# MoE round loop: clearing the four output accumulator banks and folding them into the residual once per round instead of once per layer

A Trainium2 kernel in raw Bass, reviewed for correctness before it was run.

## The reference

~~~python
import math
import jax, jax.numpy as jnp
from jax import lax
import numpy as np
D_MODEL = 1024
BATCH = 1
SEQ = 256
DEPTH = 2
N_MIXERS = 2
HEAD_DIM = 64
MEM_LEN = 256
MEM_HEADS = 4
MIX_HEADS = D_MODEL // HEAD_DIM - MEM_HEADS
SWA_Q_HEADS = MIX_HEADS
SWA_KV_HEADS = MIX_HEADS // 4
WINDOW = 128
BLOCK = 128
DIFF_HEADS = MIX_HEADS // 2
DIFF_V_DIM = 2 * HEAD_DIM
N_EXPERTS = 64
TOP_K = 8
N_GROUPS = 8
TOPK_GROUPS = 4
EXPERT_HIDDEN = D_MODEL // 4
SHARED_HIDDEN = D_MODEL // 4
ROUTED_SCALE = 2.5
MOE_BLOCK = 256
DN_ALPHA = (2.0 * DEPTH) ** 0.25
DN_BETA = (8.0 * DEPTH) ** -0.25
LN_EPS = 1e-5
NEG = -1e30
kernel_name = 'hybrid_swa_sink_diffattn_memxattn_moe_deepnorm'
def alibi_slopes(n):
    def pow2_slopes(m):
        start = 2.0 ** (-8.0 / m)
        return [start ** (i + 1) for i in range(m)]
    if (n & (n - 1)) == 0:
        s = pow2_slopes(n)
    else:
        c = 2 ** int(math.floor(math.log2(n)))
        s = pow2_slopes(c) + pow2_slopes(2 * c)[0::2][: n - c]
    return jnp.asarray(np.array(s, dtype=np.float32))
def layer_norm(x, g, b):
    xf = x.astype(jnp.float32)
    mu = jnp.mean(xf, axis=-1, keepdims=True)
    var = jnp.mean(jnp.square(xf - mu), axis=-1, keepdims=True)
    y = (xf - mu) * lax.rsqrt(var + LN_EPS) * g.astype(jnp.float32) + b.astype(jnp.float32)
    return y.astype(x.dtype)
def rms_norm(x, g):
    xf = x.astype(jnp.float32)
    y = xf * lax.rsqrt(jnp.mean(jnp.square(xf), axis=-1, keepdims=True) + LN_EPS)
    return (y * g.astype(jnp.float32)).astype(x.dtype)
def swa_sink_attention(q, k, v, sinks, slopes):
    B, S = q.shape[:2]
    nb = S // BLOCK
    g = SWA_Q_HEADS // SWA_KV_HEADS
    qb = q.reshape(B, nb, BLOCK, SWA_KV_HEADS, g, HEAD_DIM)
    kb = k.reshape(B, nb, BLOCK, SWA_KV_HEADS, HEAD_DIM)
    vb = v.reshape(B, nb, BLOCK, SWA_KV_HEADS, HEAD_DIM)
    shift = lambda t: jnp.concatenate([jnp.zeros_like(t[:, :1]), t[:, :-1]], axis=1)
    kk = jnp.concatenate([shift(kb), kb], axis=2)
    vv = jnp.concatenate([shift(vb), vb], axis=2)
    qi = jnp.arange(BLOCK)[:, None]
    kj = jnp.arange(2 * BLOCK)[None, :]
    dist = qi - kj + BLOCK
    kpos = (jnp.arange(nb)[:, None] - 1) * BLOCK + jnp.arange(2 * BLOCK)[None, :]
    valid = ((dist >= 0) & (dist < WINDOW))[None] & (kpos >= 0)[:, None, :]
    s = jnp.einsum('bnqhgd,bnkhd->bnhgqk', qb, kk).astype(jnp.float32) * (HEAD_DIM ** -0.5)
    s = s - slopes.reshape(SWA_KV_HEADS, g)[:, :, None, None] * dist.astype(jnp.float32)
    s = jnp.where(valid[None, :, None, None], s, NEG)
    sink = sinks.astype(jnp.float32).reshape(SWA_KV_HEADS, g)[None, None, :, :, None, None]
    m = jnp.maximum(jnp.max(s, axis=-1, keepdims=True), sink)
    p = jnp.exp(s - m)
    p = p / (jnp.sum(p, axis=-1, keepdims=True) + jnp.exp(sink - m))
    out = jnp.einsum('bnhgqk,bnkhd->bnqhgd', p.astype(v.dtype), vv)
    return out.reshape(B, S, SWA_Q_HEADS * HEAD_DIM)
def diff_attention(q, k, v, lam, slopes):
    B, S = q.shape[:2]
    nb = S // BLOCK
    qblocks = jnp.swapaxes(q.reshape(B, nb, BLOCK, DIFF_HEADS, 2, HEAD_DIM), 0, 1)
    kpos = jnp.arange(S)
    def one_block(args):
        qblk, n = args
        qpos = n * BLOCK + jnp.arange(BLOCK)
        dist = qpos[:, None] - kpos[None, :]
        s = jnp.einsum('bqhcd,bkhcd->bhcqk', qblk, k).astype(jnp.float32) * (HEAD_DIM ** -0.5)
        s = s - slopes[None, :, None, None, None] * dist.astype(jnp.float32)
        s = jnp.where(dist >= 0, s, NEG)
        p = jax.nn.softmax(s, axis=-1)
        a = p[:, :, 0] - lam * p[:, :, 1]
        return jnp.einsum('bhqk,bkhe->bqhe', a.astype(v.dtype), v)
    out = lax.map(one_block, (qblocks, jnp.arange(nb)))
    return jnp.swapaxes(out, 0, 1).reshape(B, S, DIFF_HEADS, DIFF_V_DIM)
def memory_attention(q, mem, w_kv):
    B, S = q.shape[:2]
    kv = mem @ w_kv
    km, vm = jnp.split(kv, 2, axis=-1)
    km = km.reshape(B, MEM_LEN, MEM_HEADS, HEAD_DIM)
    vm = vm.reshape(B, MEM_LEN, MEM_HEADS, HEAD_DIM)
    s = jnp.einsum('bshd,bmhd->bhsm', q, km).astype(jnp.float32) * (HEAD_DIM ** -0.5)
    p = jax.nn.softmax(s, axis=-1)
    out = jnp.einsum('bhsm,bmhd->bshd', p.astype(vm.dtype), vm)
    return out.reshape(B, S, MEM_HEADS * HEAD_DIM)
def moe_ffn(x, w_router, router_bias, w_gate, w_up, w_down, ws_gate, ws_up, ws_down):
    B, S, D = x.shape
    n = B * S
    xt = x.reshape(n, D)
    aff = jax.nn.sigmoid((xt @ w_router).astype(jnp.float32))
    sel = aff + router_bias.astype(jnp.float32)
    per_group = N_EXPERTS // N_GROUPS
    gscore = jnp.sum(lax.top_k(sel.reshape(n, N_GROUPS, per_group), 2)[0], axis=-1)
    gidx = lax.top_k(gscore, TOPK_GROUPS)[1]
    gmask = jnp.sum(jax.nn.one_hot(gidx, N_GROUPS, dtype=jnp.float32), axis=1) > 0
    emask = jnp.repeat(gmask, per_group, axis=1)
    eidx = lax.top_k(jnp.where(emask, sel, -jnp.inf), TOP_K)[1]
    gates = jnp.take_along_axis(aff, eidx, axis=-1)
    gates = gates / jnp.sum(gates, axis=-1, keepdims=True) * ROUTED_SCALE
    nk = n * TOP_K
    flat_e = eidx.reshape(-1)
    flat_t = jnp.repeat(jnp.arange(n, dtype=jnp.int32), TOP_K)
    flat_g = gates.reshape(-1)
    order = jnp.argsort(flat_e)
    se, st, sg = flat_e[order], flat_t[order], flat_g[order]
    counts = jnp.bincount(flat_e, length=N_EXPERTS)
    padded = (counts + MOE_BLOCK - 1) // MOE_BLOCK * MOE_BLOCK
    starts = jnp.cumsum(counts) - counts
    pends = jnp.cumsum(padded)
    pstarts = pends - padded
    dest = pstarts[se] + (jnp.arange(nk) - starts[se])
    n_rows = (nk + N_EXPERTS * (MOE_BLOCK - 1) + MOE_BLOCK - 1) // MOE_BLOCK * MOE_BLOCK
    n_blocks = n_rows // MOE_BLOCK
    row_t = jnp.full((n_rows,), n, jnp.int32).at[dest].set(st)
    row_g = jnp.zeros((n_rows,), jnp.float32).at[dest].set(sg)
    block_e = jnp.clip(jnp.searchsorted(pends, jnp.arange(n_blocks) * MOE_BLOCK, side='right'), 0, N_EXPERTS - 1)
    x_pad = jnp.concatenate([xt, jnp.zeros((1, D), xt.dtype)], axis=0)
    def expert_block(args):
        rows, e = args
        xb = x_pad[rows]
        h = jax.nn.silu(xb @ w_gate[e]) * (xb @ w_up[e])
        return h @ w_down[e]
    yb = lax.map(expert_block, (row_t.reshape(n_blocks, MOE_BLOCK), block_e)).reshape(n_rows, D)
    routed = jax.ops.segment_sum(yb * row_g[:, None].astype(yb.dtype), row_t, num_segments=n + 1)[:n]
    shared = (jax.nn.silu(xt @ ws_gate) * (xt @ ws_up)) @ ws_down
    return (routed + shared).reshape(B, S, D)
def setup_inputs(seed: int = 0) -> dict:
    key = jax.random.key(seed)
    ks = jax.random.split(key, 24)
    D = D_MODEL
    n_a = (DEPTH + 1) // 2
    n_b = DEPTH // 2
    sd = D ** -0.5
    nrm = lambda k, shape, scale: jax.random.normal(k, shape, jnp.float32) * scale
    qa, kva = SWA_Q_HEADS * HEAD_DIM, SWA_KV_HEADS * HEAD_DIM
    qb, vb = DIFF_HEADS * 2 * HEAD_DIM, DIFF_HEADS * DIFF_V_DIM
    mq = MEM_HEADS * HEAD_DIM
    w_in_a = jnp.concatenate([nrm(ks[0], (n_a, D, qa + kva), sd),
                              nrm(ks[1], (n_a, D, kva), sd * DN_BETA),
                              nrm(ks[2], (n_a, D, mq), sd)], axis=-1)
    w_in_b = jnp.concatenate([nrm(ks[3], (n_b, D, 2 * qb), sd),
                              nrm(ks[4], (n_b, D, vb), sd * DN_BETA),
                              nrm(ks[5], (n_b, D, mq), sd)], axis=-1)
    w_mem_kv = jnp.concatenate([nrm(ks[6], (DEPTH, D, mq), sd),
                                nrm(ks[7], (DEPTH, D, mq), sd * DN_BETA)], axis=-1)
    return {
        'x': nrm(ks[8], (BATCH, SEQ, D), 1.0),
        'mem': nrm(ks[9], (BATCH, MEM_LEN, D), 1.0),
        'w_in_a': w_in_a,
        'sinks': nrm(ks[10], (n_a, SWA_Q_HEADS), 0.5),
        'w_in_b': w_in_b,
        'lambda_qk': nrm(ks[11], (n_b, 4, HEAD_DIM), 0.1),
        'subln_g': 1.0 + nrm(ks[12], (n_b, DIFF_V_DIM), 0.02),
        'w_mem_kv': w_mem_kv,
        'w_out': nrm(ks[13], (DEPTH, D, D), sd * DN_BETA),
        'ln_g': 1.0 + nrm(ks[14], (DEPTH, 2, D), 0.02),
        'ln_b': nrm(ks[15], (DEPTH, 2, D), 0.02),
        'w_router': nrm(ks[16], (DEPTH, D, N_EXPERTS), sd),
        'router_bias': nrm(ks[17], (DEPTH, N_EXPERTS), 0.01),
        'w_gate': nrm(ks[18], (DEPTH, N_EXPERTS, D, EXPERT_HIDDEN), sd),
        'w_up': nrm(ks[19], (DEPTH, N_EXPERTS, D, EXPERT_HIDDEN), sd),
        'w_down': nrm(ks[20], (DEPTH, N_EXPERTS, EXPERT_HIDDEN, D), EXPERT_HIDDEN ** -0.5 * DN_BETA),
        'w_shared_gate': nrm(ks[21], (DEPTH, D, SHARED_HIDDEN), sd),
        'w_shared_up': nrm(ks[22], (DEPTH, D, SHARED_HIDDEN), sd),
        'w_shared_down': nrm(ks[23], (DEPTH, SHARED_HIDDEN, D), SHARED_HIDDEN ** -0.5 * DN_BETA),
    }
def reference(x, mem, w_in_a, sinks, w_in_b, lambda_qk, subln_g, w_mem_kv, w_out, ln_g, ln_b,
              w_router, router_bias, w_gate, w_up, w_down, w_shared_gate, w_shared_up, w_shared_down):
    B, S, D = x.shape
    slopes_a = alibi_slopes(SWA_Q_HEADS)
    slopes_b = alibi_slopes(DIFF_HEADS)
    qa, kva = SWA_Q_HEADS * HEAD_DIM, SWA_KV_HEADS * HEAD_DIM
    qb, vb = DIFF_HEADS * 2 * HEAD_DIM, DIFF_HEADS * DIFF_V_DIM
    for i in range(DEPTH):
        j = i // N_MIXERS
        if i % N_MIXERS == 0:
            h = x @ w_in_a[j]
            q, k, v, q_mem = jnp.split(h, [qa, qa + kva, qa + 2 * kva], axis=-1)
            mix = swa_sink_attention(q.reshape(B, S, SWA_Q_HEADS, HEAD_DIM),
                                     k.reshape(B, S, SWA_KV_HEADS, HEAD_DIM),
                                     v.reshape(B, S, SWA_KV_HEADS, HEAD_DIM),
                                     sinks[j], slopes_a)
        else:
            h = x @ w_in_b[j]
            q, k, v, q_mem = jnp.split(h, [qb, 2 * qb, 2 * qb + vb], axis=-1)
            lam_init = 0.8 - 0.6 * math.exp(-0.3 * i)
            lp = lambda_qk[j].astype(jnp.float32)
            lam = jnp.exp(jnp.sum(lp[0] * lp[1])) - jnp.exp(jnp.sum(lp[2] * lp[3])) + lam_init
            o = diff_attention(q.reshape(B, S, DIFF_HEADS, 2, HEAD_DIM),
                               k.reshape(B, S, DIFF_HEADS, 2, HEAD_DIM),
                               v.reshape(B, S, DIFF_HEADS, DIFF_V_DIM), lam, slopes_b)
            mix = (rms_norm(o, subln_g[j]) * (1.0 - lam_init)).reshape(B, S, vb)
        mem_out = memory_attention(q_mem.reshape(B, S, MEM_HEADS, HEAD_DIM), mem, w_mem_kv[i])
        y = jnp.concatenate([mix, mem_out], axis=-1) @ w_out[i]
        x = layer_norm(DN_ALPHA * x + y, ln_g[i, 0], ln_b[i, 0])
        f = moe_ffn(x, w_router[i], router_bias[i], w_gate[i], w_up[i], w_down[i],
                    w_shared_gate[i], w_shared_up[i], w_shared_down[i])
        x = layer_norm(DN_ALPHA * x + f, ln_g[i, 1], ln_b[i, 1])
    return x
_drawn_inputs = setup_inputs
def setup_inputs(seed=0):
    import zlib
    import numpy as np
    out = dict(_drawn_inputs(seed))
    spreads = {}
    factors = {'sinks': 2.99, 'subln_g': 3.894}
    for name, (base, spread) in spreads.items():
        noise = np.random.default_rng([zlib.crc32(name.encode()), seed]).standard_normal(out[name].shape)
        drawn = base * np.exp(spread * noise) if base else spread * noise
        out[name] = __import__('jax').numpy.asarray(drawn.astype(out[name].dtype))
    for name, factor in factors.items():
        out[name] = (out[name] * factor).astype(out[name].dtype)
    return out
~~~

## The kernel before

This version passed the check below.

Parts that the change does not touch are left out, as marked.

~~~python
import math
from contextlib import ExitStack
import numpy as np
import concourse.bass as bass
from concourse import mybir
F32 = mybir.dt.float32
BF16 = mybir.dt.bfloat16
F32R = mybir.dt.float32r
I32 = mybir.dt.int32
ALU = mybir.AluOpType
ACT = mybir.ActivationFunctionType
AX_X = mybir.AxisListType.X
P = 128
D = 1024
SEQ = 256
MEM = 256
HD = 64
DEPTH = 2
MEM_HEADS = 4
MIX_HEADS = D // HD - MEM_HEADS
KV_HEADS = MIX_HEADS // 4
DIFF_HEADS = MIX_HEADS // 2
NE = 64
NGROUP = 8
PER_GROUP = NE // NGROUP
TOPK_GROUPS = 4
HID = D // 4
ROUTED_SCALE = 2.5
ALPHA = (2.0 * DEPTH) ** 0.25
LN_EPS = 1e-5
SCALE = HD ** -0.5
WINDOW = 128
KV_COLS = 2 * KV_HEADS * HD
KT = D // P
TT = SEQ // P
FT = HID // P
SLOTS = 64
TILE_SLOTS = SLOTS // TT
NO_SLOT = 1.0e6
RING = 4
SLOT_F32 = 3 * KT * HID
PAIRS = NE // 2
UNROLL = RING // 2
STEPS = PAIRS // UNROLL
OCTET = 8
OCT_PAIRS = OCTET // 2
OCTETS = NE // OCTET
MASKED = -1.0e32
BIG = 1.0e30
NBUF = 4
# ... lines 51 to 60 left out
def build_trunk(nc, x_in, mem_in, w_in_a, sinks, w_in_b, lambda_qk, subln_g, w_mem_kv, w_out, ln_g, ln_b,
# ... lines 62 to 107 left out
    with ExitStack() as ctx:
        def sb(name, shape, dt=F32):
            return ctx.enter_context(nc.sbuf_tensor(name, shape, dt))
        named = {}
        def sem(name):
            if name not in named:
                named[name] = ctx.enter_context(nc.semaphore(name))
# ... lines 115 to 137 left out
        hidrow = work[:, 4096:4352]
        hT = work[:, 4352:4608].rearrange("p (f s) -> p f s", f=FT)
        sg = work[:, 4608:4864]
        hot = [work[:, 4864 + i * 128:4992 + i * 128].bitcast(BF16).rearrange("p (t s) -> p t s", t=TT) for i in range(2)]
        yhalf = over("yhalf", [P, 2, D], work_at + 4 * 5120, F32R)
        hot8 = over("hot8", [P, TT, OCTET * TILE_SLOTS], work_at + 4 * 7168, F32R)
        back = [over(f"back{i}", [P, TT, P], work_at + 4 * (8192 + 256 * i), F32R) for i in range(OCT_PAIRS)]
        hsT = work[:, 7680:8192].rearrange("p (f n) -> p f n", f=FT)
        sgs = work[:, 5120:5632].rearrange("p (t n) -> p t n", t=TT)
        hsrow = work[:, 5632:6144].rearrange("p (t n) -> p t n", t=TT)
        shared_wd = acc[:]
        scratch = acc[:].rearrange("p t n -> p (t n)")
        score = [scratch[:, i * 257:(i + 1) * 257] for i in range(NBUF)]
        prob = [scratch[:, 1028 + i * 257:1028 + (i + 1) * 257] for i in range(3)] + [work[:, 8192:8449]]
        soft = [over(f"soft{i}", [P, 256], xhalf_at + 1024 * i) for i in range(3)] + [work[:, 8450:8706]]
        softT = [over(f"softT{i}", [P, 2, P], xhalf_at + 4096 + 1024 * i) for i in range(2)]
        negmax = sb("negmax", [P, 32])
        rowsum = sb("rowsum", [P, 32])
        rden = sb("rden", [P, 32])
        ident = sb("ident", [P, P])
        ident_bf = sb("ident_bf", [P, P], BF16)
        ones = sb("ones", [P, P], BF16)
        zeros = sb("zeros", [P, 512], BF16)
        before = sb("before", [P, P], BF16)
        negdist = [sb(f"negdist{l}", [P, 2 * P]) for l in range(DEPTH)]
        iota0 = sb("iota0", [P, TT * 3 * TILE_SLOTS])
        slot_no = sb("slot_no", [P, TT * 3 * TILE_SLOTS])
        slots_in_pair = slot_no[:, 0:TT * SLOTS].rearrange("p (t s) -> p t s", s=SLOTS)
        slots_in_tile = slot_no[:].rearrange("p (t s) -> p t s", s=3 * TILE_SLOTS)[:, :, 0:TILE_SLOTS]
        lower = sb("lower", [P, NGROUP, NGROUP])
        sinkrow = sb("sinkrow", [P, MIX_HEADS])
        biasrow = sb("biasrow", [P, DEPTH, NE])
        lamrow = sb("lamrow", [P, 4, HD])
        sublnrow = sb("sublnrow", [P, 2 * HD])
        lamv = sb("lamv", [P, 8])
        lamp = sb("lamp", [P, 2, HD])
        eps = sb("eps", [P, 1])
        stats = sb("stats", [P, TT, 2, 6])
        mv = sb("mv", [P, TT, 2])
        std = sb("std", [P, TT, 1])
        rstd = sb("rstd", [P, TT, 1])
        hsq = sb("hsq", [P, 12])
        square = work[:, 8706:8834]
        hstd = sb("hstd", [P, 12])
        hrstd = sb("hrstd", [P, 12])
        wr = sb("wr", [P, DEPTH, KT, NE])
        rsc = sb("rsc", [P, TT, NE])
        aff = sb("aff", [P, TT, NE])
        sel = sb("sel", [P, TT, NE])
        top2 = sb("top2", [P, TT, NGROUP, 8])
        gsc = sb("gsc", [P, TT, NGROUP])
        cmp1 = sb("cmp1", [P, TT, NGROUP, NGROUP])
        cmp2 = sb("cmp2", [P, TT, NGROUP, NGROUP])
        grank = sb("grank", [P, TT, NGROUP])
        gmask = sb("gmask", [P, TT, NGROUP])
        goff = sb("goff", [P, TT, NGROUP])
        top8 = sb("top8", [P, TT, 8])
        chosen = sb("chosen", [P, TT, NE], BF16)
        gate = sb("gate", [P, TT, NE])
        gparts = sb("gparts", [P, TT, NE, 3], BF16)
        gcol = sb("gcol", [P, 2])
        gsum = sb("gsum", [P, TT])
        grec = sb("grec", [P, TT])
        rank = sb("rank", [P, TT, NE])
        cmax = sb("cmax", [P, 1])
        more = sb("more", [P, 3])
        nround = sb("nround", [P, 1])
        nround_i = sb("nround_i", [P, DEPTH], I32)
        banks = [ctx.enter_context(nc.psum_tensor(f"bank{i}", [P, 512], F32)) for i in range(8)]
        yb = banks[0:2]
        sums = banks[4:8]
        up_bank, gate_bank = banks[2], banks[3]
        gather_bank = (0, 1, 2, 0, 1, 2, 0, 2)
        hT_cols = slice(HID, HID + FT * P)
        shared_gu = ((banks[4][:, 0:HID], banks[4][:, HID:2 * HID]), (banks[6][:, 0:HID], banks[2][:, 0:HID]))
        shared_hT = (banks[5], banks[1])
        def by_row_run(w):
            return w.rearrange("(p k) n -> p k n", k=KT)
# ... lines 216 to 283 left out
        IDENT = 2
        CONSTS = 17
        ROWS = 3 + DEPTH
# ... lines 287 to 364 left out
        def _(pool):
# ... lines 366 to 379 left out
            for l in range(DEPTH):
                nd = negdist[l]
                step(pool.iota(nd[:], pattern=[[1, 2 * P]], base=-P, channel_multiplier=-1,
                               allow_small_or_imprecise_dtypes=True))
                step(pool.affine_select(out=nd[:], in_=nd[:], compare_op=ALU.is_ge, fill=MASKED, base=P,
                                        pattern=[[-1, 2 * P]], channel_multiplier=1))
# ... lines 386 to 389 left out
            for t in range(TT):
                step(pool.iota(iota0[:, 3 * t * TILE_SLOTS:(3 * t + 1) * TILE_SLOTS], pattern=[[1, TILE_SLOTS]], base=1,
                               channel_multiplier=0, allow_small_or_imprecise_dtypes=True))
            step(pool.memset(lower[:], 1.0))
            step(pool.affine_select(out=lower[:], in_=lower[:], compare_op=ALU.is_gt, fill=0.0, base=0,
                                    pattern=[[1, NGROUP], [-1, NGROUP]], channel_multiplier=0))
            step(pool.memset(eps[:], LN_EPS))
            step(pool.memset(zeros[:], 0.0))
            assert n == CONSTS
            for l in range(DEPTH):
# ... lines 400 to 412 left out
                for j in range(len(jobs[l]) + 1):
                    if l == 0 and j + 2 < len(jobs[l]):
                        sink(j + 2)
                    if j >= 1:
# ... lines 417 to 423 left out
                        if s >= NBUF:
                            pool.wait_ge(sem("turning"), (0 if l == 0 else len(products[0])) + len(before_old))
                            pool.wait_ge(sem("softened"), s - 2)
                        pool.tensor_scalar(soft[s % NBUF][:, 0:w], prob[s % NBUF][:, 0:w], rden[:, j - 1:j], None, ALU.mult)\
                            .then_inc(sem("softened"), 1)
                t = TT - 1
# ... lines 430 to 433 left out
        def _(pe):
# ... lines 435 to 452 left out
            for l in range(DEPTH):
# ... lines 454 to 480 left out
                def out_part(n, cs):
# ... lines 482 to 486 left out
                    for c in cs:
                        start = n not in y_begun
                        y_begun.add(n)
                        done = y_done[n] = y_done[n] + 1
                        last = pe.matmul(bank_at(g)[:], mixT[:, c, t * P:(t + 1) * P],
# ... lines 492 to 631 left out
                J = len(jobs[l])
                base = 0 if l == 0 else len(jobs[0])
                pbase = 0 if l == 0 else len(products[0])
                def scores(pair):
# ... lines 636 to 646 left out
                    for j in pair:
# ... lines 648 to 655 left out
                        pe.matmul(score_bank(base + j)[:, 0:w], q[lo:lo + HD, tile, n * P:(n + 1) * P], kk[lo:lo + HD, ktile, 0:w],
                                  start=True, stop=True).then_inc(sem("scored"), 1)
                def turn(j):
                    if j not in products[l]:
# ... lines 660 to 742 left out
                def shared_turn(t):
                    pe.wait_ge(sem(f"shared_h_{l}"), t + 1)
                    for f in range(FT):
                        last = pe.transpose(shared_hT[t][:, f * P:(f + 1) * P], hsrow[:, t, f:HID:FT], ident[:])
                    last.then_inc(sem(f"shared_turned_{l}"), 1)
                def shared_down(q, r):
                    t, half = q // 2, q % 2
                    pe.wait_ge(sem(f"shared_wd_landed_{l}"), 16)
                    pe.wait_ge(sem(f"shared_hT_{l}"), t + 1)
                    pe.wait_ge(sem(f"shared_rest_{l}"), r + 1)
                    for f in range(FT):
                        pe.matmul(sums[q][:], hsT[:, f, t * P:(t + 1) * P], shared_wd[:, f, half * 512:half * 512 + 512],
                                  start=False, stop=False)
                bank_free(pe, G[l, "logit"])
                if l == 0:
                    pe.wait_ge(sem("rows"), ROWS * 16)
                logits(0)
                landed(pe, it)
                evacuated(pe, G[l, "y2"])
                shared_part(0, 0, range(KT - 2))
                turn_x(l, "xr1", 4 * l, 1, 0)
                shared_part(0, 0, range(KT - 2, KT))
                logits(1).then_inc(sem("group"), 1)
                shared_part(0, 1).then_inc(sem(f"shared_gu_{l}"), 1)
                evacuated(pe, G[l, "logit"])
                shared_part(1, 0).then_inc(sem(f"shared_gated_{l}"), 1)
                shared_part(1, 1, range(2))
                pe.wait_ge(sem("const"), CONSTS)
                pe.wait_ge(sem("chosen"), l + 1)
                g = G[l, "rank"]
                bank_free(pe, g)
                bank = bank_at(g)
                both = chosen[:].rearrange("p t e -> p (t e)")
                product(bank[:, 0:TT * NE], [(before[:], both)])
                product(bank[:, TT * NE:2 * TT * NE], [(ones[:], both)]).then_inc(sem("group"), 1)
                shared_part(1, 1, range(2, KT)).then_inc(sem(f"shared_gu_{l}"), 1)
                shared_turn(0)
                for n in (3, 2, 0, 1):
                    if n == 0:
                        pe.wait_ge(sem(f"shared_h_{l}"), 1)
                    elif n == 1:
                        pe.wait_ge(sem(f"shared_hT_{l}"), 1)
                    elif n == 2:
                        pe.wait_ge(sem(f"shared_silu_{l}"), 2)
                    pe.matmul(sums[n][:], zeros[:, 0:P], zeros[:], start=True, stop=False)
                shared_turn(1)
                pe.wait_ge(sem(f"routed_{l}"), 1)
                rounds = pe.value_load(nround_i[0:1, l:l + 1], min_val=0, max_val=3) + 1
                def s_(name):
                    return sem(f"{name}_{l}")
                def chunk_out(O, c):
                    pe.wait_ge(s_(("xg_act", "xg_dve")[c % 2]), 4 * O + c // 2 + 2)
                def gather(O, backs):
                    pe.wait_ge(s_("hot8_ready"), O + 1)
                    for k in range(KT):
                        earlier = [c for c in range(k) if gather_bank[c] == gather_bank[k]]
                        if earlier:
                            chunk_out(O, earlier[-1])
                        if k == 1:
                            pe.wait_ge(sem(f"shared_hT_{l}"), TT)
                        if k == 1 and backs is not None:
                            pe.wait_ge(s_("back_ready"), backs + 1)
                            pe.wait_ge(s_("gcol_ready"), backs + 1)
                        for t in range(TT):
                            last = product(banks[gather_bank[k]][:, t * 256:(t + 1) * 256],
                                           [(xhalf[:, part, t, k * P:(k + 1) * P], hot8[:, t, :]) for part in range(2)])
                        last.then_inc(s_("gathered"), 1)
                def turn_back(U, e, b):
                    pe.wait_ge(s_("hot_ready"), U + 1)
                    pe.wait_ge(s_("back_ready"), U + 1)
                    pe.wait_ge(s_("gcol_ready"), U + 1)
                    for t in range(TT):
                        pe.transpose(banks[1][:, t * 64:64 + t * 64].bitcast(BF16), hot[b][:, t, :], ident_bf[:])
                    product(banks[1][:, 128:134],
                            [(hot[b][:, t, :], gparts[:, t, bass.ds(e, 2), :].rearrange("p e i -> p (e i)")) for t in range(TT)])\
                        .then_inc(s_("hot_used"), 1)
                def slots_of(e):
                    return slice(e * SLOTS, (e + 1) * SLOTS)
                def gate_up(U, O, j, rs):
                    b = j % 2
                    for e in range(2):
                        pe.wait_ge(s_(f"gate_landed{2 * b + e}"), rs * 16 + 16)
# ... lines 825 to 844 left out
                def down(U, b, rs, gathers, turned):
# ... lines 846 to 849 left out
                    for half in range(2):
# ... lines 851 to 857 left out
                            for e in range(2):
                                last = pe.matmul(yb[half][slots_of(e), :], hT[:, f, slots_of(e)],
                                                 w[e][:, f, half * 512:half * 512 + 512], start=(f == 0), stop=(f == FT - 1))
                        last.then_inc(s_("down_done"), 1)
                def scatter_quarter(q, b, stop=False):
                    t, half = q // 2, q % 2
                    for n in range(2):
                        mm = pe.matmul(sums[q][:], back[b][:, t, :], yhalf[:, n, half * 512:half * 512 + 512],
                                       start=False, stop=stop and n == 1)
                    return mm
                def scatter(U, b, quarters=range(4)):
                    pe.wait_ge(s_("y_parted"), 2 * U + 2)
                    for q in quarters:
                        scatter_quarter(q, b)
                def unit(r, o, j, first=False, last=False, shared=None):
                    O = r * OCTETS + o
                    U = O * OCT_PAIRS + j
                    b = j % 2
                    rs = 2 * O + j // 2
                    gate_up(U, O, j, rs)
                    if not first:
                        scatter(U - 1, (j - 1) % OCT_PAIRS, (0, 1))
                    if not last:
                        turn_back(U + 1, OCTET * o + 2 * j + 2, 1 - b)
                    turn_h(U)
                    if not first:
                        scatter(U - 1, (j - 1) % OCT_PAIRS, (2, 3))
                    if shared is not None:
                        shared_down(shared, r)
                    ahead = not last and j == OCT_PAIRS - 1
                    if ahead:
                        gather(O + 1, U + 2)
                    down(U, b, rs, O + 1 + ahead, U + 1 + (not last))
                pe.wait_ge(sem("xlo"), TT * (l + 1))
                with pe.Fori(0, rounds) as r:
                    gather(r * OCTETS, None)
                    chunk_out(r * OCTETS, 4)
                    pe.wait_ge(s_("gates_set"), 1)
                    turn_back(r * PAIRS, 0, 0)
                    for j in range(OCT_PAIRS):
                        unit(r, 0, j, first=(j == 0), shared=(0, 1, None, None)[j])
                    with pe.Fori(1, OCTETS - 1) as o:
                        for j in range(OCT_PAIRS):
                            unit(r, o, j)
                    for j in range(OCT_PAIRS):
                        unit(r, OCTETS - 1, j, last=(j == OCT_PAIRS - 1), shared=(2, 3, None, None)[j])
                    for half in range(2):
                        pe.wait_ge(s_("y_parted"), r * (2 * PAIRS) + (2 * PAIRS - 1 + half))
                        for t in range(TT):
                            scatter_quarter(2 * t + half, OCT_PAIRS - 1, True).then_inc(s_("summed"), 1)
        def by_expert(row):
            return row.rearrange("p (e t s) -> p t e s", t=TT, s=TILE_SLOTS)
        def by_tile(bank):
            return bank[:].rearrange("p (t e s) -> p t e s", t=TT, s=TILE_SLOTS)
        def kv_heads(eng, copy, n):
            src = bank_at(G[0, f"k{n}"])
            for head in ((0, 1) if n == 0 else (2,)):
                half = src[head % 2 * HD:(head % 2 + 1) * HD, 0:SEQ]
                copy(kT[0:HD, head, :], half)
                last = copy(kT[HD:2 * HD, head, :], half)
            return last
        def rows_out(dst, t, half):
            return dst[:, 4 * half:4 * half + 4, t * P:(t + 1) * P]
        @block.scalar
        def _(act):
            read = sem("read_by_A")
            def load_norm(n):
                for i, w in enumerate((ln_g, ln_b)):
                    act.dma_start(lnrow[:, i, :], w[n // 2, n % 2:n % 2 + 1, :].broadcast_to([P, D]))\
                       .then_inc(sem(f"lnrow{n}"), 16)
            def norm_std(n, t):
                act.wait_ge(sem("stats"), TT * n + t + 1)
                act.activation(std[:, t, :], mv[:, t, 1:2], ACT.Sqrt, bias=eps[:]).then_inc(sem("std"), 1)
            def copy(dst, src):
                return act.activation(dst, src, ACT.Copy)
# ... lines 933 to 935 left out
            for l in range(DEPTH):
# ... lines 937 to 977 left out
                J = len(jobs[l])
# ... lines 979 to 1046 left out
                for t in range(TT):
                    act.wait_ge(sem((f"shared_gu_{l}", f"shared_gated_{l}")[t]), 1)
                    act.activation(sgs[:, t, :], shared_gu[t][0], ACT.Silu).then_inc(sem(f"shared_silu_{l}"), 1)
                for t in range(TT):
                    act.wait_ge(sem(f"shared_turned_{l}"), t + 1)
                    copy(hsT[:, :, t * P:(t + 1) * P], shared_hT[t][:, 0:FT * P].rearrange("p (f s) -> p f s", f=FT))\
                        .then_inc(sem(f"shared_hT_{l}"), 1)
                def s_(name):
                    return sem(f"{name}_{l}")
# ... lines 1056 to 1072 left out
                def unit(r, o, j, last=False):
                    O = r * OCTETS + o
                    U = O * OCT_PAIRS + j
# ... lines 1076 to 1081 left out
                    y_out(U)
                act.sem_inc(s_("xg_act"), 1)
                act.sem_inc(s_("back_ready"), 1)
                act.sem_inc(s_("hT_ready"), 1)
                act.wait_ge(s_("routed"), 1)
                rounds = act.value_load(nround_i[0:1, l:l + 1], min_val=0, max_val=3) + 1
                with act.Fori(0, rounds) as r:
                    gathered(r * OCTETS)
                    back_out(r * PAIRS, 0)
# ... lines 1091 to 1103 left out
        def _(dve):
# ... lines 1105 to 1113 left out
            def scaled(dst, src):
                return dve.tensor_scalar(dst, src, SCALE, None, ALU.mult)
            def statistics(src, t, half):
                return dve.bn_stats(stats[:, t, half, :], src[:, t, half * 512:half * 512 + 512])
            def norm(n, src, t):
                dve.bn_aggr(mv[:, t, :], stats[:, t, :, :]).then_inc(sem("stats"), 1)
                dve.wait_ge(sem("stats"), TT * n + t + 1)
                dve.wait_ge(sem(f"lnrow{n}"), 32)
                link(dve.scalar_tensor_tensor(out=x[:, t, :], in0=src[:, t, :], scalar=mv[:, t, 0:1], in1=lnrow[:, 0, :],
                                              op0=ALU.subtract, op1=ALU.mult))
                dve.wait_ge(sem("std"), TT * n + t + 1)
                link(dve.reciprocal(rstd[:, t, :], std[:, t, :]))
                parts = 2 if n == 2 * DEPTH - 1 and t == TT - 1 else 1
                for i in range(parts):
                    cols = slice(i * D // parts, (i + 1) * D // parts)
                    last = dve.scalar_tensor_tensor(out=x[:, t, cols], in0=x[:, t, cols], scalar=rstd[:, t, :], in1=lnrow[:, 1, cols],
                                                    op0=ALU.mult, op1=ALU.add)
                    if i < parts - 1:
                        last.then_inc(sem("half_normed"), 1)
                last.then_inc(sem("normed"), 1)
            for l in range(DEPTH):
# ... lines 1135 to 1169 left out
                else:
                    link(dve.tensor_tensor(lamp[:], lamrow[:, 0:4:2, :], lamrow[:, 1:4:2, :], ALU.mult))
                    dve.tensor_reduce(lamv[:, 0:2], lamp[:], AX_X, ALU.add).then_inc(sem("lam_sum"), 1)
                    dve.wait_ge(sem("lam_exp"), 1)
                    dve.scalar_tensor_tensor(out=lamv[:, 4:5], in0=lamv[:, 3:4], scalar=-lam_init, in1=lamv[:, 2:3],
                                             op0=ALU.add, op1=ALU.subtract)
                    link(dve.tensor_scalar(sublnrow[:], sublnrow[:], 1.0 - lam_init, None, ALU.mult))
                base = 0 if l == 0 else len(jobs[0])
                pbase = 0 if l == 0 else len(products[0])
                J = len(jobs[l])
                def bias(j):
# ... lines 1181 to 1188 left out
                    else:
                        dve.scalar_tensor_tensor(out=dst, in0=negdist[l][:, (1 - n) * P:2 * P], scalar=slopes[l][h], in1=src,
                                                 op0=ALU.mult, op1=ALU.add).then_inc(sem("score_read"), 1)
                def maximum(j):
                    kind, h, n, c = jobs[l][j]
# ... lines 1194 to 1196 left out
                    if kind == "self" and l == 0:
                        dve.wait_ge(sem("sink_set"), j + 1)
                        dst = score[s % NBUF][:, 0:w + 1]
                    dve.tensor_reduce(negmax[:, j:j + 1], dst, AX_X, ALU.max, negate=True).then_inc(sem("biased"), 1)
                def soften(j):
                    kind, h, n, c = jobs[l][j]
# ... lines 1203 to 1206 left out
                    if kind == "self" and l == 1 and c == 1:
                        dve.wait_ge(sem("rden"), s + 1)
                        link(dve.tensor_tensor(rden[:, col], rden[:, col], lamv[:, 4:5], ALU.mult))
                        dve.wait_ge(sem("turning"), pbase + len([q for q in products[l] if q <= j - NBUF]))
                        dve.wait_ge(sem("softened"), s)
                        dve.scalar_tensor_tensor(out=soft[s % NBUF][:, 0:w], in0=prob[s % NBUF][:, 0:w], scalar=rden[:, col],
                                                 in1=soft[(s - 1) % NBUF][:, 0:w], op0=ALU.mult, op1=ALU.add)\
                           .then_inc(sem("softened"), 1)
                for i in range(J // 2 + 1):
# ... lines 1216 to 1218 left out
                        for j in (2 * i - 2, 2 * i - 1):
                            maximum(j)
                        for j in (2 * i - 2, 2 * i - 1):
                            soften(j)
                    fillers_out(i)
                if l == 1:
                    dve.wait_ge(sem("headed"), pbase + len(products[l]))
                    dve.wait_ge(sem("head_std"), 1)
                    link(dve.reciprocal(hrstd[:], hstd[:]))
                    for h in range(DIFF_HEADS):
                        for t in range(TT):
                            hd = heads[:, t, h * P:(h + 1) * P]
                            dve.scalar_tensor_tensor(out=hd, in0=hd, scalar=hrstd[:, TT * h + t:TT * h + t + 1], in1=sublnrow[:],
                                                     op0=ALU.mult, op1=ALU.mult).then_inc(sem("heads_normed"), 1)
                    for n in (0, 2):
                        take(copy, mixT[:, 2 * n:2 * n + 2, :], "heads", 2, SEQ, n)
                for n in range(4):
                    t, half = n // 2, n % 2
                    g = G[l, f"y{n}"]
                    filled(dve, g)
                    xs = x[:, t, half * 512:half * 512 + 512]
                    dve.scalar_tensor_tensor(out=xs, in0=xs, scalar=ALPHA, in1=bank_at(g)[:], op0=ALU.mult, op1=ALU.add)\
                       .then_inc(read, 1)
                    evacuated(dve, g)
                    last = statistics(x, t, half)
                    if half == 1:
                        link(last)
                        norm(2 * l, x, t)
                    if n == 2:
                        dve.wait_ge(sem("xhi"), TT * l + 1)
                        dve.tensor_tensor(by_chunk(xhalf[:, 1, 0, :]), by_column(x[:, 0, :]), by_chunk(xhalf[:, 0, 0, :].bitcast(F32)),
                                          ALU.subtract).then_inc(sem("xlo"), 1)
                for n in range(2):
                    g = G[l, "xr1"] + n
                    filled(dve, g)
                    copy(xT[:, 4 * n:4 * n + 4, P:2 * P], bank_of(g, 4, P)).then_inc(read, 1)
                dve.tensor_copy(slot_no[:], iota0[:]).then_inc(sem(f"slots_set_{l}"), 1)
                dve.sem_inc(sem(f"shared_rest_{l}"), 1)
                dve.sem_inc(sem(f"gcol_ready_{l}"), 1)
                dve.sem_inc(sem(f"xg_dve_{l}"), 1)
                dve.sem_inc(sem(f"hot_used_{l}"), 2)
                dve.sem_inc(sem(f"gathered_{l}"), 1)
                if l == 0:
                    dve.wait_ge(sem("rows"), ROWS * 16)
                evacuated(dve, G[l, "logit"])
                link(dve.tensor_scalar(aff[:], rsc[:], 1.0, None, ALU.add))
                link(dve.reciprocal(aff[:], aff[:]))
                link(dve.tensor_tensor(sel[:], aff[:], biasrow[:, l:l + 1, :].broadcast_to([P, TT, NE]), ALU.add))
                for t in range(TT):
                    for n in range(NGROUP):
                        last = dve.max(top2[:, t, n, :], sel[:, t, n * PER_GROUP:(n + 1) * PER_GROUP])
                link(last)
                link(dve.tensor_tensor(gsc[:], top2[:, :, :, 0], top2[:, :, :, 1], ALU.add))
                this = gsc[:].rearrange("p t (g o) -> p t g o", o=1).broadcast_to([P, TT, NGROUP, NGROUP])
                other = gsc[:].rearrange("p t (o g) -> p t o g", o=1).broadcast_to([P, TT, NGROUP, NGROUP])
                dve.tensor_tensor(cmp1[:], other, this, ALU.is_gt)
                link(dve.tensor_tensor(cmp2[:], other, this, ALU.is_equal))
                later = lower[:].rearrange("p (o g) h -> p o g h", o=1).broadcast_to([P, TT, NGROUP, NGROUP])
                link(dve.tensor_tensor(cmp2[:], cmp2[:], later, ALU.mult))
                link(dve.tensor_tensor(cmp1[:], cmp1[:], cmp2[:], ALU.add))
                link(dve.tensor_reduce(grank[:], cmp1[:], AX_X, ALU.add))
                link(dve.tensor_scalar(gmask[:], grank[:], float(TOPK_GROUPS), None, ALU.is_lt))
                link(dve.tensor_scalar(goff[:], gmask[:], BIG, -BIG, ALU.mult, ALU.add))
                def to_members(groups):
                    return groups.rearrange("p t (g o) -> p t g o", o=1).broadcast_to([P, TT, NGROUP, PER_GROUP])
                grouped = sel[:].rearrange("p t (g e) -> p t g e", g=NGROUP)
                link(dve.tensor_tensor(grouped, grouped, to_members(gmask[:]), ALU.mult))
                link(dve.tensor_tensor(grouped, grouped, to_members(goff[:]), ALU.add))
                for t in range(TT):
                    last = dve.max(top8[:, t, :], sel[:, t, :])
                link(last)
                for t in range(TT):
                    last = dve.match_replace(rsc[:, t, :], top8[:, t, :], sel[:, t, :], -2.0 * BIG)
                link(last)
                dve.tensor_tensor(chosen[:], rsc[:], sel[:], ALU.not_equal).then_inc(sem("chosen"), 1)
                def shared_hidden(t):
                    dve.wait_ge(sem(f"shared_silu_{l}"), t + 1)
                    dve.wait_ge(sem(f"shared_gu_{l}"), t + 1)
                    dve.tensor_tensor(hsrow[:, t, :], sgs[:, t, :], shared_gu[t][1], ALU.mult)\
                       .then_inc(sem(f"shared_h_{l}"), 1)
                def s_(name):
                    return sem(f"{name}_{l}")
# ... lines 1301 to 1315 left out
                filled(dve, g)
                link(dve.scalar_tensor_tensor(out=rank[:], in0=bank_of(g, TT, NE), scalar=1.0, in1=chosen[:], op0=ALU.add, op1=ALU.mult))
                one_hot8(0, 0, 0)
                link(dve.tensor_reduce(cmax[:], bank_at(g)[:, TT * NE:2 * TT * NE], AX_X, ALU.max))
# ... lines 1320 to 1322 left out
                evacuated(dve, g)
                link(dve.tensor_reduce(nround[:], more[:], AX_X, ALU.add))
                dve.tensor_copy(nround_i[:, l:l + 1], nround[:]).then_inc(sem(f"routed_{l}"), 1)
                shared_hidden(1)
                one_hot(0, 0, 0, 0)
                link(dve.tensor_tensor(gate[:], aff[:], chosen[:], ALU.mult))
                link(dve.tensor_reduce(gsum[:], gate[:], AX_X, ALU.add))
                link(dve.reciprocal(grec[:], gsum[:]))
                for t in range(TT):
                    last = dve.tensor_scalar(gate[:, t, :], gate[:, t, :], grec[:, t:t + 1], ROUTED_SCALE, ALU.mult, ALU.mult)
                link(last)
                gp = [gparts[:, :, :, i] for i in range(3)]
# ... lines 1335 to 1338 left out
                dve.wait_ge(sem(f"routed_{l}"), 1)
                rounds = dve.value_load(nround_i[0:1, l:l + 1], min_val=0, max_val=3) + 1
                def gathered(O):
                    for k in range(1, KT, 2):
                        dve.wait_ge(s_("gathered"), KT * O + k + 2)
                        copy(by_expert(xg[:, k, :]), by_tile(banks[gather_bank[k]])).then_inc(s_("xg_dve"), 1)
                def slot_gates(U, b):
                    dve.wait_ge(s_("back_ready"), U + 2)
                    for e in range(2):
                        half = slice(e * SLOTS, (e + 1) * SLOTS)
                        last = dve.tensor_reduce(gcol[half, b:b + 1], banks[1][half, 128 + 3 * e:131 + 3 * e], AX_X, ALU.add)
                    last.then_inc(s_("gcol_ready"), 1)
                def hidden(U, b):
# ... lines 1352 to 1354 left out
                    dve.scalar_tensor_tensor(out=hidrow, in0=sg, scalar=gcol[:, b:b + 1], in1=up_bank[:, 0:HID],
                                             op0=ALU.mult, op1=ALU.mult).then_inc(s_("h_ready"), 1)
                def y_out(U):
                    for half in range(2):
                        part = slice(half * 512, half * 512 + 512)
                        dve.wait_ge(s_("y_first"), 2 * U + half + 1)
                        dve.tensor_tensor(yhalf[:, 1, part], yb[half][:], yhalf[:, 0, part].bitcast(F32), ALU.subtract)\
                           .then_inc(s_("y_parted"), 1)
                def unit(r, o, j, last=False):
                    O = r * OCTETS + o
                    U = O * OCT_PAIRS + j
                    b = j % 2
                    if not last:
                        one_hot(U + 1, OCTET * o + 2 * j + 2, 1 - b, r)
                    hidden(U, b)
                    if last:
                        dve.memset(hsT, 0.0).then_inc(s_("shared_rest"), 1)
                        dve.tensor_scalar(slot_no[:], slot_no[:], float(TILE_SLOTS), None, ALU.add).then_inc(s_("slots_set"), 1)
                        one_hot8(O + 1, 0, r + 1)
                        one_hot(U + 1, 0, 0, r + 1)
                    if not last:
                        slot_gates(U + 1, 1 - b)
                    if j == 0 and not last_octet:
                        one_hot8(O + 1, OCTET * o + OCTET, r)
                    if not last and j == OCT_PAIRS - 1:
                        gathered(O + 1)
                    y_out(U)
                with dve.Fori(0, rounds) as r:
                    last_octet = False
                    gathered(r * OCTETS)
                    slot_gates(r * PAIRS, 0)
                    for j in range(OCT_PAIRS):
                        unit(r, 0, j)
                    with dve.Fori(1, OCTETS - 1) as o:
                        for j in range(OCT_PAIRS):
                            unit(r, o, j)
                    last_octet = True
                    for j in range(OCT_PAIRS):
                        unit(r, OCTETS - 1, j, last=(j == OCT_PAIRS - 1))
                for n in range(4):
                    t, half = n // 2, n % 2
                    dve.wait_ge(s_("summed"), 4 * rounds + (2 * half + t - 3))
                    xs = x[:, t, half * 512:half * 512 + 512]
                    link(dve.scalar_tensor_tensor(out=xs, in0=xs, scalar=ALPHA, in1=sums[n][:], op0=ALU.mult, op1=ALU.add))
                    last = statistics(x, t, half)
                    if half == 1:
                        link(last)
                        norm(2 * l + 1, x, t)
_INS = ["x", "mem", "w_in_a", "sinks", "w_in_b", "lambda_qk", "subln_g", "w_mem_kv", "w_out", "ln_g", "ln_b", "w_router",
        "router_bias", "w_gate", "w_up", "w_down", "w_shared_gate", "w_shared_up", "w_shared_down"]
def kernel(**inputs):
    import concourse.bacc as bacc
    from concourse.bass_utils import run_bass_kernel_spmd
    nc = bacc.Bacc("TRN2", target_bir_lowering=False, num_devices=1)
    arrays, args = {}, []
    for name in _INS:
        a = np.ascontiguousarray(inputs[name])
        arrays[f"in_{name}"] = a
        args.append(nc.dram_tensor(f"in_{name}", a.shape, mybir.dt.from_np(a.dtype), kind="ExternalInput").ap())
    out = nc.dram_tensor("out_x", (1, SEQ, D), F32, kind="ExternalOutput").ap()
    build_trunk(nc, *args, out)
    r = run_bass_kernel_spmd(nc, [arrays], core_ids=[0])
    return r.results[0]["out_x"]
~~~

## The change

The four PSUM accumulators `sums` used to be zeroed once before the round loop and read once after the last round. This version zeroes them at the start of every round, after that round's first gather, and the vector engine adds them into `x` at the end of every round. A one-column tile `alpha` holds `ALPHA` for the first round and 1.0 afterwards, so the residual is scaled only once. A new semaphore `sums_read` hands the banks back from the vector engine to the tensor engine, and layer-norm statistics follow after the loop.

~~~diff
--- before.py
+++ after.py
@@ -171,8 +171,9 @@
         sublnrow = sb("sublnrow", [P, 2 * HD])
         lamv = sb("lamv", [P, 8])
         lamp = sb("lamp", [P, 2, HD])
         eps = sb("eps", [P, 1])
+        alpha = sb("alpha", [P, 1])
         stats = sb("stats", [P, TT, 2, 6])
         mv = sb("mv", [P, TT, 2])
         std = sb("std", [P, TT, 1])
         rstd = sb("rstd", [P, TT, 1])
@@ -776,16 +777,8 @@
                 product(bank[:, 0:TT * NE], [(before[:], both)])
                 product(bank[:, TT * NE:2 * TT * NE], [(ones[:], both)]).then_inc(sem("group"), 1)
                 shared_part(1, 1, range(2, KT)).then_inc(sem(f"shared_gu_{l}"), 1)
                 shared_turn(0)
-                for n in (3, 2, 0, 1):
-                    if n == 0:
-                        pe.wait_ge(sem(f"shared_h_{l}"), 1)
-                    elif n == 1:
-                        pe.wait_ge(sem(f"shared_hT_{l}"), 1)
-                    elif n == 2:
-                        pe.wait_ge(sem(f"shared_silu_{l}"), 2)
-                    pe.matmul(sums[n][:], zeros[:, 0:P], zeros[:], start=True, stop=False)
                 shared_turn(1)
                 pe.wait_ge(sem(f"routed_{l}"), 1)
                 rounds = pe.value_load(nround_i[0:1, l:l + 1], min_val=0, max_val=3) + 1
                 def s_(name):
@@ -891,8 +884,17 @@
                 pe.wait_ge(sem("xlo"), TT * (l + 1))
                 with pe.Fori(0, rounds) as r:
                     gather(r * OCTETS, None)
                     chunk_out(r * OCTETS, 4)
+                    for n in (3, 2, 0, 1):
+                        if n == 0:
+                            pe.wait_ge(s_("shared_h"), 1)
+                        elif n == 1:
+                            pe.wait_ge(s_("shared_hT"), 1)
+                        elif n == 2:
+                            pe.wait_ge(s_("shared_silu"), 2)
+                        pe.wait_ge(s_("sums_read"), 4 * r + 1)
+                        pe.matmul(sums[n][:], zeros[:, 0:P], zeros[:], start=True, stop=False)
                     pe.wait_ge(s_("gates_set"), 1)
                     turn_back(r * PAIRS, 0, 0)
                     for j in range(OCT_PAIRS):
                         unit(r, 0, j, first=(j == 0), shared=(0, 1, None, None)[j])
@@ -1252,8 +1254,11 @@
                     g = G[l, "xr1"] + n
                     filled(dve, g)
                     copy(xT[:, 4 * n:4 * n + 4, P:2 * P], bank_of(g, 4, P)).then_inc(read, 1)
                 dve.tensor_copy(slot_no[:], iota0[:]).then_inc(sem(f"slots_set_{l}"), 1)
+                dve.memset(alpha[:], ALPHA).then_inc(sem(f"alpha_set_{l}"), 1)
+                dve.wait_ge(sem(f"alpha_set_{l}"), 1)
+                dve.sem_inc(sem(f"sums_read_{l}"), 1)
                 dve.sem_inc(sem(f"shared_rest_{l}"), 1)
                 dve.sem_inc(sem(f"gcol_ready_{l}"), 1)
                 dve.sem_inc(sem(f"xg_dve_{l}"), 1)
                 dve.sem_inc(sem(f"hot_used_{l}"), 2)
@@ -1390,17 +1395,22 @@
                             unit(r, o, j)
                     last_octet = True
                     for j in range(OCT_PAIRS):
                         unit(r, OCTETS - 1, j, last=(j == OCT_PAIRS - 1))
-                for n in range(4):
-                    t, half = n // 2, n % 2
-                    dve.wait_ge(s_("summed"), 4 * rounds + (2 * half + t - 3))
-                    xs = x[:, t, half * 512:half * 512 + 512]
-                    link(dve.scalar_tensor_tensor(out=xs, in0=xs, scalar=ALPHA, in1=sums[n][:], op0=ALU.mult, op1=ALU.add))
-                    last = statistics(x, t, half)
-                    if half == 1:
-                        link(last)
-                        norm(2 * l + 1, x, t)
+                    for half in range(2):
+                        for t in range(TT):
+                            dve.wait_ge(s_("summed"), 4 * r + (2 * half + t + 1))
+                            xs = x[:, t, half * 512:half * 512 + 512]
+                            dve.scalar_tensor_tensor(out=xs, in0=xs, scalar=alpha[:], in1=sums[2 * t + half][:], op0=ALU.mult, op1=ALU.add)\
+                               .then_inc(s_("sums_read"), 1)
+                    dve.memset(alpha[:], 1.0).then_inc(s_("alpha_set"), 1)
+                    dve.wait_ge(s_("alpha_set"), r + 2)
+                dve.wait_ge(s_("sums_read"), 4 * rounds + 1)
+                for t in range(TT):
+                    for half in range(2):
+                        last = statistics(x, t, half)
+                    link(last)
+                    norm(2 * l + 1, x, t)
 _INS = ["x", "mem", "w_in_a", "sinks", "w_in_b", "lambda_qk", "subln_g", "w_mem_kv", "w_out", "ln_g", "ln_b", "w_router",
         "router_bias", "w_gate", "w_up", "w_down", "w_shared_gate", "w_shared_up", "w_shared_down"]
 def kernel(**inputs):
     import concourse.bacc as bacc
~~~

## The check

The check is the build for the chip, then a run in the instruction-level simulator with its race detector on. The run must end, and the outputs must be finite and agree with the reference within bounds. The ways it can end:

A. it passes
B. a data race: two accesses to the same memory (SBUF, PSUM or DRAM) that nothing orders, a PSUM bank conflict among them
C. a semaphore race: a wait that different increments can meet, or an increment or clear that is not ordered with a wait and can change what the wait sees
D. deadlock or hang: instructions wait on each other for ever, whether the build finds the cycle, the simulator stops, or the run times out
E. NaN or inf turns up in an output or on the way
F. wrong values: finite, but they differ from the reference by more than the check allows
G. a read of memory that was never written or still holds another tile's data, or an access out of bounds
H. the build refuses the kernel: no space, an operand or instruction that the hardware rules do not allow, or a check of the builder such as low-precision accumulation
I. the chip stops the program with an error

## The review, before the run

**Handover of `sums` (banks 4 to 7).** PE zeroes and accumulates, and DVE reads.
- PE waits `sums_read >= 4 * r + 1`. DVE supplies one `sem_inc` per layer and four increments per round, so the value is 1 before round 0 and 5 after it. The wait for round 1 is 5, which means all four reads are done.
- In the other direction, PE increments `summed` in the order half 0 (t = 0, 1), then half 1 (t = 0, 1). DVE waits `4 * r + (2 * half + t + 1)` in the same order and reads `sums[2 * t + half]`.
- While DVE reads bank 4, PE is on banks 6, 5 and 7, so no bank is shared.

**First-round clearing.** The old tenants are `shared_gu[0]` in bank 4, `shared_hT[0]` in bank 5 and half of `shared_gu[1]` in bank 6. Their waits (`shared_h` 1, `shared_hT` 1, `shared_silu` 2) moved with the matmuls. Bank 7 was cleared earlier before and is now cleared later, so its order is no weaker.

**Waits removed before `shared_turn(1)`.** That call waits `shared_h >= 2`, which implies both Silu reads. ACT's copy of bank 5 is unrelated to bank 1. `gather` waits `shared_hT >= TT` before it touches bank 1.

**Deadlock.** At the end of a round DVE waits for `summed`. PE needs only `y_parted` for that, and DVE has already issued it in `y_out`. PE may then enter the next `gather` and stall at `chunk_out` on `xg_dve`. DVE reaches `gathered` after its four adds, which need nothing more from PE. The zeroing wait needs only those adds. There is no cycle.

**`x` across rounds.** Round r+1 reads `xs` that round r wrote on the same engine. The order is add, `sums_read`, PE wait, PE matmuls, `summed`, DVE wait. After the loop, `wait_ge(s_("sums_read"), 4 * rounds + 1)` precedes `statistics`. Other readers of `x` feed `xhalf` and `xT`. PE waits `xlo` before the loop, and the transposes are earlier PE work, so both precede `summed`.

**`alpha`.** The initial memset gives `alpha_set` 1 and is waited for. Round r raises it to r+2, and `wait_ge(s_("alpha_set"), r + 2)` follows, so every read comes after the matching write. Layer 1 uses its own semaphore, and the layer-0 reads are covered by the post-loop wait.

**Least trusted place.** `dve.memset(alpha[:], 1.0)` directly follows four `scalar_tensor_tensor` instructions that read `alpha`, with no wait on `sums_read` between them.
- This is write-after-read on one engine. The Trainium skill's PSUM page calls the VectorE queue strict FIFO. Its "VectorE: DVE Perf Modes" page documents stale same-engine data for read-after-write, which this is not.
- The kernel relies on in-order completion elsewhere: several `dve.max` calls are followed by one `link(last)`.
- A detector that demanded a semaphore for this direction too would report a race here.

**Values.** Round 0 gives `ALPHA*x + sums`, and later rounds give `x + sums`. `hsT` is cleared in the last unit of each round, so `shared_down` adds zero from round 1 on. `start=True` on the zero matmul resets the bank each round, so nothing is counted twice. Only the rounding order differs.

**Build.** `alpha` is `[P, 1]`, and a pointer scalar with a PSUM `in1` already occurs in `hidden`. Loop expressions such as `4 * r + 1` match forms already used. Four more semaphores and one column of SBUF are a small risk.

Chances: A 76%, B 13%, C 2%, D 3%, E 1%, F 2%, G 1%, H 2%, I 0%.

Forecast: A

## The result

The version failed with a data race.

~~~text
RaceCondition: Single-core race (core 0)
WRITE(alpha) without proper synchronization with prior op READ(alpha) which is DVE instruction #418, but this WRITE is only synchronized with DVE instructions through #414.
Prior Instruction I-6618 : DVE TensorScalarPtr wait:S[summed_0]>=R[DVE_tmp_6615] out=[dt.float32@x_set+1536:[[2048, 128], [1, 512]]] in=[dt.float32@x_set+1536:[[2048, 128], [1, 512]], dt.float32@alpha_set:[[1, 128], [1, 1]], dt.float32@bank7_set:[[512, 128], [1, 512]]] op0=AluOpType.mult reverse0=False op1=AluOpType.add reverse1=False apply_transpose=False is_tensor_scalar_addr=False is_scalar_tensor_tensor=True is_tensor_tensor_scan=False negate_second_output=False  update:S[sums_read_0]++1
Current Instruction I-6619 : DVE Memset out=[dt.float32@alpha_set:[[1, 128], [1, 1]]] mode=Const constant=1065353216  update:S[alpha_set_0]++1
~~~

## The repair

A later version passed the same check. Against the failing version:

~~~diff
--- before.py
+++ after.py
@@ -1396,21 +1396,21 @@
                     last_octet = True
                     for j in range(OCT_PAIRS):
                         unit(r, OCTETS - 1, j, last=(j == OCT_PAIRS - 1))
                     for half in range(2):
                         for t in range(TT):
                             dve.wait_ge(s_("summed"), 4 * r + (2 * half + t + 1))
                             xs = x[:, t, half * 512:half * 512 + 512]
                             dve.scalar_tensor_tensor(out=xs, in0=xs, scalar=alpha[:], in1=sums[2 * t + half][:], op0=ALU.mult, op1=ALU.add)\
                                .then_inc(s_("sums_read"), 1)
+                    dve.wait_ge(s_("sums_read"), 4 * r + 5)
                     dve.memset(alpha[:], 1.0).then_inc(s_("alpha_set"), 1)
                     dve.wait_ge(s_("alpha_set"), r + 2)
-                dve.wait_ge(s_("sums_read"), 4 * rounds + 1)
                 for t in range(TT):
                     for half in range(2):
                         last = statistics(x, t, half)
                     link(last)
                     norm(2 * l + 1, x, t)
 _INS = ["x", "mem", "w_in_a", "sinks", "w_in_b", "lambda_qk", "subln_g", "w_mem_kv", "w_out", "ln_g", "ln_b", "w_router",
         "router_bias", "w_gate", "w_up", "w_down", "w_shared_gate", "w_shared_up", "w_shared_down"]
 def kernel(**inputs):
     import concourse.bacc as bacc
~~~

## Why

**The fault.** The change adds this at the foot of every round on the vector engine:

`dve.memset(alpha[:], 1.0).then_inc(s_("alpha_set"), 1)`

It follows four `scalar_tensor_tensor` instructions that read `alpha` through `scalar=alpha[:]`. No wait between the reads and the write says that the reads have finished.

The message identifies both sides.
- The memset constant 1065353216 is 0x3F800000, the float 1.0, so the write is the one at the end of a round and not the initial `dve.memset(alpha[:], ALPHA)`.
- The reader writes `x_set+1536` and takes `bank7_set`. Element 1536 is 1024 + 512, so t = 1 and half = 1, and `sums[2 * t + half]` is `sums[3]`, bank 7. This is the last of the four adds.
- `summed_0` and `sums_read_0` place it in layer 0.

**Why no order exists.** The last wait on the vector engine before the memset is `dve.wait_ge(s_("summed"), 4 * r + (2 * half + t + 1))`, which is 4r + 4 for the last add. PE raises `summed` from its final scatter matmuls, after waiting on `y_parted`, which the vector engine raises in `y_out`. So the wait tells the vector engine that its own `y_out` instructions completed. It says nothing of the adds, which come after.

That fits "only synchronized with DVE instructions through #414". If #414 is the second `tensor_tensor` of the last `y_out`, the four adds are #415 to #418, and #418 is the named reader. This numbering is inferred; the message prints only #414 and #418.

The adds do raise `sums_read`, but in the failing version the vector engine waits on it only after the loop: `dve.wait_ge(s_("sums_read"), 4 * rounds + 1)`. Inside the loop only PE waits on it, at the next zeroing. The wait on `alpha_set` comes after the memset and orders it against later reads, not earlier ones.

**The repair.** The line that removes the race is `dve.wait_ge(s_("sums_read"), 4 * r + 5)` in front of the memset. The semaphore holds 1 from `sem_inc`, plus four per finished round, so 4r + 5 is reached exactly when all four adds of round r have completed. That covers the named read and the three before it. It is a real completion wait on the readers, so it is a cure and does not merely silence the check.

The deleted post-loop wait has no part in the cure. In the last round, r is `rounds - 1` and the new wait asks for 4·(rounds − 1) + 5 = 4·rounds + 1, the value the deleted line asked for. `statistics` therefore still follows completed adds.

The rest of the change was left alone and passed with the repair: the per-round zeroing, the `sums_read` handover to PE, and the reads of `x`.

**Not settled.** The message does not say which trip it caught. The same gap exists in every round, round 0 included. It names only one of the four reads; that the other three were equally uncovered follows from the code, and not from a separate report.

## On a chip

Nothing shown settles whether a chip would go wrong: the Trainium skill's page "VectorE: DVE Perf Modes" measures stale data for a read after a write without a semaphore, and gives no measurement of a write after a read. If the memset did land before the last add had loaded `alpha`, then by the code only round 0 could suffer, with part of `x` scaled by 1.0 instead of `ALPHA`, since later rounds overwrite 1.0 with 1.0.

## The review in hindsight

The review found the exact place, listing the memset after four readers under "Least trusted place", and gave B 13%, but forecast A. It even wrote that "A detector that demanded a semaphore for this direction too would report a race here."

The step that went wrong was discounting the doubt with "The kernel relies on in-order completion elsewhere: several `dve.max` calls are followed by one `link(last)`." That precedent was not compared with the new code. There, going by how `link` is used (its body is not printed), a wait does exist: it sits on the last producer and covers the earlier ones. It shows that one wait can serve several instructions, not that none is needed. At the memset there is no wait on any of the four adds.

The other support, strict FIFO order, is a statement about issue on the chip. The forecast leaned on it without evidence that the race detector would credit it.

The missing wait could be read off the code before any run; that the detector reports this direction on one engine is shown by its message. Listing what the vector engine has waited for at the memset gives `summed` at 4r + 4, which reaches back only to `y_out`. The semaphore that the adds raise, `sums_read`, is waited for by the vector engine only after the loop. The review quoted that post-loop wait as protection for `statistics` and for layer 1's `alpha`, and it noted that the memset inside the loop had none, but did not count that as a race.

## What to carry to other kernels

When a change overwrites a small operand tile that earlier instructions on the same engine have read, look for a wait on those readers' completion; in this run the race detector did not take program order on the vector engine as enough for a write after a read. For each such write, list what the engine has already waited for and how far back in its own stream that reaches. A wait placed after the write, or after the loop, does not protect the write.
